# A change to a kernel

A Trainium2 kernel in raw Bass. Each change is traced through the code before it is run; then its result is given, and at the end why.

## The inputs

From the reference program:

~~~python
D_MODEL = 1024
BATCH = 1
SEQ = 256
DEPTH = 1
N_MEM = 256
D_MIX = D_MODEL
DN_HEADS = 4
DN_HEAD_DIM = 128
DN_WIDTH = DN_HEADS * DN_HEAD_DIM
CONV_WIDTH = 4
CHUNK = 64
S5_WIDTH = D_MIX - DN_WIDTH
S5_CH_PER_GROUP = 16
S5_GROUPS = S5_WIDTH // S5_CH_PER_GROUP
S5_STATE = 64
X_HEADS = 4
X_HEAD_DIM = D_MODEL // X_HEADS
D_FF = -(-8 * D_MODEL // (3 * 256)) * 256
EPS = 1e-6
OFF_Q = 0
OFF_K = OFF_Q + DN_WIDTH
OFF_V = OFF_K + DN_WIDTH
OFF_Z = OFF_V + DN_WIDTH
OFF_A = OFF_Z + DN_WIDTH
OFF_B = OFF_A + DN_HEADS
OFF_U = OFF_B + DN_HEADS
D_IN = OFF_U + S5_WIDTH
DEPTH_2 = 2
HEAD_DIM = 64
N_HEADS = D_MODEL // HEAD_DIM
N_SB_HEADS = N_HEADS // 2
N_MOBA_HEADS = N_HEADS - N_SB_HEADS
N_FOX_HEADS = N_HEADS
Q_BLOCK = 128
MOBA_BLOCK = 256
MOBA_TOPK = 3
ROPE_THETA = 10000.0
MEM_LEN = 256
XA_HEADS = 4
XA_HEAD_DIM = 64
XA_DIM = XA_HEADS * XA_HEAD_DIM
D_FF_2 = 2816
CONV_WIDTH_2 = 3
RMS_EPS = 1e-6
NEG_INF = -1e9
N_EVEN = (DEPTH_2 + 1) // 2
N_ODD = DEPTH_2 // 2
def setup_inputs(seed=0):
    out = dict(first_inputs(seed))
    for name, value in second_inputs(seed + 1).items():
        if name != "x":
            out[name + "_2"] = value
    return out
def setup_inputs(seed=0):
    import zlib
    import numpy as np
    out = dict(_drawn_inputs(seed))
    spreads = {}
    factors = {'norm_mix_g': 3.097,
     'dn_norm_g': 4.849,
     's5_a_re': 8.0,
     's5_a_im': 3.014,
     's5_b_re': 4.348,
     's5_b_im': 4.272,
     's5_c_re': 4.276,
     's5_c_im': 4.274,
     's5_log_dt': 3.15,
     's5_b_glu': 8.0,
     'norm_x_g': 8.0,
     'norm_mem_g': 8.0,
     'norm_ffn_g': 3.123,
     'norm_mix_g_2': 3.486,
     'norm_xa_g_2': 8.0,
     'norm_mem_g_2': 8.0,
     'norm_ffn_g_2': 2.951,
     'ffn_conv_b_2': 2.914,
     'final_norm_g_2': 2.791}
    for name, (base, spread) in spreads.items():
        noise = np.random.default_rng([zlib.crc32(name.encode()), seed]).standard_normal(out[name].shape)
        drawn = base * np.exp(spread * noise) if base else spread * noise
        out[name] = __import__('jax').numpy.asarray(drawn.astype(out[name].dtype))
    for name, factor in factors.items():
        out[name] = (out[name] * factor).astype(out[name].dtype)
    return out
~~~

## The kernel

This version passes the check below. Parts that the changes do not touch are left out, as marked.

~~~python
import itertools
from contextlib import ExitStack
import numpy as np
import concourse.bass as bass
from concourse import mybir
P = 128
T = 256
D = 1024
KD = D // P
TT = T // P
F32, F32R, BF16, I32 = mybir.dt.float32, mybir.dt.float32r, mybir.dt.bfloat16, mybir.dt.int32
ACT = mybir.ActivationFunctionType
# ... lines 13 to 15 left out
NF = 22
# ... lines 17 to 62 left out
SLOT = {x: s for s, x in enumerate(in_turn())}
ROW_OF = [ROW[name] + j for name, j in SLOT]
FIRST = {name: SLOT[name, 0] for name in ROW}
# ... lines 66 to 102 left out
NEXT_V = {"mx0": "ab_v", "mx1": "fox_v"}
# ... lines 104 to 147 left out
    half = 32
# ... lines 149 to 155 left out
class Signals:
    def __init__(self, nc, ctx, known):
        self.nc, self.ctx, self.known = nc, ctx, known
        self.sems, self.counts, self.events = {}, {}, {}
    def sem(self, label):
        if label not in self.sems:
            self.sems[label] = self.ctx.enter_context(self.nc.semaphore(label))
            self.counts[label] = 0
        return self.sems[label]
    def inc(self, label, *events, by=1):
        sem = self.sem(label)
        self.counts[label] += by
        for e in events:
            assert e not in self.events, e
            self.events[e] = (label, self.counts[label])
        return sem, by
    def at(self, event):
        if self.known is None:
            return self.sem("first_pass"), 1
        label, value = self.known[event]
        return self.sem(label), value
# ... lines 177 to 202 left out
def build(nc, io, known):
    with ExitStack() as ctx:
        sig = Signals(nc, ctx, known)
        inc, at, last = sig.inc, sig.at, sig.last
# ... lines 207 to 214 left out
        AH, AL = (A_PARTS[:, :, i, :] for i in range(2))
# ... lines 216 to 218 left out
        H = sb("h", [P, KD, T])
# ... lines 220 to 224 left out
        R, MR1, MR2 = (sb(n, [P, T])[:] for n in ("rstd", "mem_rstd1", "mem_rstd2"))
        RC = sb("rstd_cols", [P, 3, TT])
        SQ = sb("squares", [P, 2, T])
        SMALL = sb("small", [P, 512])
        ONES_D = sb("ones_d", [P, P])
# ... lines 230 to 232 left out
        PS = ctx.enter_context(nc.psum_tensor("banks", [P, 8, 512], F32))
        bank = [PS[:, i, :] for i in range(8)]
        def area(at_col, *shape):
            n = int(np.prod(shape))
            assert at_col + n <= ARENA_COLS, (at_col, n)
            v = ARENA[:, at_col:at_col + n]
            if len(shape) == 2:
                v = v.rearrange("p (a b) -> p a b", a=shape[0])
            if len(shape) == 3:
                v = v.rearrange("p (a b c) -> p a b c", a=shape[0], b=shape[1])
            return v
        def par(name, i=0, rows=slice(0, P), n=1):
            return PARS[rows, PAR[name] + i:PAR[name] + i + n]
        def con(name, w=None, at_=0, rows=slice(0, P)):
            c = CON[name] + at_
            return CONS[rows, c:c + w]
# ... lines 249 to 254 stand in the diff
        def sel(h, lo, n, w=P):
            return CONS[lo:lo + n, CON["ident"] + lo + h:CON["ident"] + lo + h + 1].to_broadcast([n, w])
# ... lines 257 to 262 left out
        A = (AH, AL)
# ... lines 264 to 306 left out
        GATE = sb("gates", [P, 2, T])
        SS = GATE[:, 0, :]
# ... lines 309 to 314 stand in the diff
        SBA = [area(7680 + 768 * i, 2, 384) for i in range(2)]
        SBM = [area(9216 + 768 * i, 2, 384) for i in range(2)]
# ... lines 317 to 334 left out
        def _(sp):
            sp.dma_start(PARS[:], io["pars"]).then_inc(*inc("pars_landed", "pars", by=16))
            sp.dma_start(H[:], io["x"]).then_inc(*inc("x_landed", "x", by=16))
            for s in range(SLOTS):
                if s == 2:
                    sp.dma_start(CONS[:], io["cons"]).then_inc(*inc("cons_landed", "cons", by=16))
                if s == 3:
                    sp.dma_start(BRE, io["b_re"]).then_inc(*inc("b_re_landed", "b_re", by=16))
                    sp.dma_start(BIM, io["b_im"]).then_inc(*inc("b_im_landed", "b_im", by=16))
                    sp.dma_start(CRE, io["c_re"]).then_inc(*inc("c_re_landed", "c_re", by=16))
                    sp.dma_start(CIM, io["c_im"]).then_inc(*inc("c_im_landed", "c_im", by=16))
                if s == 5:
                    sp.dma_start(MEM1, io["mem1"]).then_inc(*inc("mem1_landed", "mem1", by=16))
                    sp.dma_start(MEM2, io["mem2"]).then_inc(*inc("mem2_landed", "mem2", by=16))
                if s == FIRST["w_out"] + 6:
                    sp.wait_ge(*at(("o", 1)))
                    sp.dma_start(MEM2L, io["mem2"]).then_inc(*inc("mem2_again", "mem2l", by=16))
                if s == FIRST["ffn0"] + 8:
                    sp.wait_ge(*at(("h", "f0", 0)))
                    sp.dma_start(LATE, io["late"]).then_inc(*inc("late_landed", "late", by=16))
                    sp.dma_start(POSI, io["pos"].to_broadcast([P, T])).then_inc(*inc("pos_landed", "pos", by=16))
                if s >= RAW_SLOTS:
# ... lines 357 to 367 stand in the diff
            def acc_take(key):
                if ACC_BEFORE[key]:
# ... lines 370 to 412 left out
            def tok_slot(name, j, x, x_ready, sums=None, middle=None):
# ... lines 414 to 417 left out
                for b in range(8 * j // w, 8 * (j + 1) // w):
# ... lines 419 to 426 left out
                    for tt in range(TT):
                        out = acc((name, nh, tt))[:, 0:w * P]
                        cols = slice(tt * P, tt * P + P)
# ... lines 430 to 446 left out
            def rstd_cols(tag, src, b=bank[2]):
                pe.wait_ge(*at(("r", tag)))
                for tt in range(TT):
                    ins = tp(b[:, T + 32 * tt:T + 32 * tt + 32], src[0:32, tt * P:tt * P + P], ident[0:32, 0:32])
                ins.then_inc(*inc("sums_done", ("rc_ps", tag)))
# ... lines 452 to 551 left out
            def delta_y(l):
# ... lines 553 to 556 left out
                for n in range(8):
# ... lines 558 to 562 left out
                    elif l == 5:
                        for q in (0, 2):
                            ins = mm(b[BAND[q + 1], 32 * n:32 * n + 32], LT[BAND[q], n, 32 * q + 32:32 * q + 64],
                                     XC[BAND[q], n, :], start=True, stop=True, tile_position=(32 * q, 32 * q + 32),
                                     skip_group_check=True)
# ... lines 568 to 571 left out
            def delta_p(l):
# ... lines 573 to 585 left out
                for n in range(8):
                    if l == 5:
                        for q in (1, 3):
                            ins = mm(b[BAND[q - 1], 32 * n:32 * n + 32], Y5[BAND[q], n, :], XTC[BAND[q], n, :],
                                     start=True, stop=True, tile_position=(32 * q, 32 * q - 32),
                                     skip_group_check=True)
# ... lines 592 to 726 left out
            def x_turn(h):
# ... lines 728 to 732 left out
                ins.then_inc(*inc("turned_done", ("tp", "xa", h)))
# ... lines 734 to 753 left out
            late = lambda k: ("whole", "mem2l", k)
            fm("m_k1", 0, MEM2L, late, ahead_of={2: lambda: x_scores(3), 6: lambda: x_turn(2)})
# ... lines 756 to 769 stand in the diff
                        pe.wait_ge(*at(("row_scaled", tt, half)))
                        for m in range(4 * half, 4 * half + 4):
                            ins = tp(bank[4 * tt + m // 2][:, m % 2 * P:(m % 2 + 1) * P],
                                     VF[:, tt, m * P:(m + 1) * P], ident)
                            if m % 2:
                                ins.then_inc(*inc("turned_done", ("fin_turned", tt, m // 2)))
            def ffn(name, tag):
                s = FIRST[name]
                for f in range(NF + 1):
                    if f < NF:
                        for g in range(2):
                            out = acc_take((name, 2 * f + g))[:, 0:T]
                            slot_ready(s)
                            for k in range(KD):
# ... lines 784 to 791 left out
                                    ins = mm(out, w[1], BH[:, k, :], start=False, stop=k == KD - 1)
                                else:
# ... lines 794 to 821 stand in the diff
                        pe.wait_ge(*at((name, "rows_out", half, tt)))
                    for m in range(4 * half, 4 * half + 4):
                        for tt in range(TT):
                            ins = tp(bank[4 + m // 2][:, m % 2 * T + tt * P:m % 2 * T + (tt + 1) * P],
                                     VF[:, tt, m * P:(m + 1) * P], ident)
                        if m % 2:
                            ins.then_inc(*inc("turned_done", (name, "bank", m // 2)))
# ... lines 829 to 832 left out
            def pair_turn(tag, p):
# ... lines 834 to 837 left out
                ins.then_inc(*inc("turned_done", ("tp", tag, p)))
# ... lines 839 to 866 left out
            def sb_scores(p):
                pe.wait_ge(*at(("ab_q", "scaled", p)))
                pe.wait_ge(*at(("ab_k", "scaled", p)))
                if p == 0:
                    pe.wait_ge(*at(("rc", "mx0")))
                if p >= 2:
                    pe.wait_ge(*at(("sb_arg", p - 2)))
                for e, b in enumerate(pair_banks(p)):
                    mm(bank[b][:, 0:T], KF[HALF[e], p, 0:P], QF[HALF[e], p, :], start=True, stop=True,
                       skip_group_check=True)
                for e, b in enumerate(pair_banks(p)):
                    ins = mm(bank[b][:, T:T + P], KF[HALF[e], p, P:T], QF[HALF[e], p, P:T], start=False, stop=True,
                             skip_group_check=True)
                ins.then_inc(*inc("scores_done", ("s", "sb", p)))
            def sb_cum(p):
                pe.wait_ge(*at(("sb_sp", p)))
                for e, b in enumerate(pair_banks(p)):
                    M = SBM[p % 2][:, e, :]
                    mm(bank[b][:, 0:T], con("n_tri", P), M[:, 0:T], start=False, stop=True, skip_group_check=True)
                    mm(bank[b][:, P:T], con("n_ones", P), M[:, T:T + P], start=False, stop=True,
                       skip_group_check=True)
                    ins = mm(bank[b][:, T:T + P], con("n_tri", P), M[:, T:T + P], start=False, stop=True,
                             skip_group_check=True)
# ... lines 890 to 959 left out
            def memory_attention(l):
# ... lines 961 to 970 left out
                for h in range(4):
# ... lines 972 to 978 left out
                    ins.then_inc(*inc("turned_done", ("tp", tag, h)))
# ... lines 980 to 996 left out
            def fox_scores(p):
# ... lines 998 to 1005 left out
                for e, b in enumerate(pair_banks(p)):
                    pick = FOX_SEL[0:96, 2 * p + e:2 * p + e + 1]
                    for tt in range(TT):
                        out = bank[b][:, tt * P:tt * P + (tt + 1) * P]
                        mm(out, CB[0:96, 0, tt * P:(tt + 1) * P], pick.to_broadcast([96, (tt + 1) * P]),
                           start=False, stop=False, skip_group_check=True)
                        mm(out, pick.to_broadcast([96, P]), CB[0:96, 1, 0:(tt + 1) * P],
                           start=False, stop=False, skip_group_check=True)
                    ins = mask(b)
# ... lines 1015 to 1023 stand in the diff
                if u < 16:
# ... lines 1025 to 1032 stand in the diff
                    pair_turn("fox", FOX_TURN_AT[u])
                if u in FOX_VALUES_AT:
                    p = FOX_VALUES_AT[u]
                    pair_values("fox", p, ("pt", "fox", p), turned[p])
            residual("fox_o", B, lambda k: ("att_in", "fox", k), ahead_of={4: lambda: last_values("fox", "fox")})
            for m in range(2):
                fm("m_q1", m, A, lambda k: ("a_lo", "xa1", k), whole_sum="xa1")
# ... lines 1040 to 1043 left out
        def _(act):
            do = nc.scalar.activation
            done = [0]
            def ahead(s):
                while done[0] < ready_by(s):
                    n = SPLIT[done[0]]
                    act.wait_ge(*at(("w_raw", n)))
                    if done[0] >= SPLIT_SLOTS:
                        act.wait_ge(*at(("slot", SPLIT[done[0] - SPLIT_SLOTS])))
                    do(WHI[:, ring(n), :], RAW[:, n % RAW_SLOTS, :], ACT.Copy).then_inc(
                        *inc("w_hi_made", ("w_hi", n)))
                    done[0] += 1
            def ln_exp():
                act.preload_act_table_set("natural_log_exp_and_others")
            def silu_set():
                act.preload_act_table_set("silu_and_others")
            def square(tag, m, src, ready, scale=1.0):
# ... lines 1061 to 1065 left out
                do(dst, src, ACT.Square, scale=scale).then_inc(*inc("squares", ("sq", tag, m)))
            def hi(tag, m, x, src, ready, after=None, key="a_hi"):
# ... lines 1068 to 1070 left out
                do(x[0][:, m, :], src, ACT.Copy).then_inc(*inc("input_hi", (key, tag, m)))
            def hi_gained(tag, m, x, src, g, ready):
                act.wait_ge(*at(ready))
                do(x[0][:, m, :], src, ACT.Copy, scale=par(g, m)).then_inc(*inc("input_hi", ("a_hi", tag, m)))
            def rstd(tag, dst, src=None, label=None):
                act.wait_ge(*at(("sum", tag, KD - 1)))
                eps = con("eps", 1, rows=HALF[0]) if label else eps_c
                label = label or tag
                do(dst, bank[2][:, 0:T] if src is None else src, ACT.Ln, bias=eps).then_inc(*inc("rstd", ("r_ln", label)))
                act.wait_ge(*at(("r_ln", label)))
                do(dst, dst, ACT.Exp, scale=-0.5).then_inc(*inc("rstd", ("r", label)))
            def step(ins):
                ins.then_inc(*inc("scalar_step"))
                act.wait_ge(*last("scalar_step"))
            def s5_trig():
# ... lines 1086 to 1090 left out
                do(SMALL[:, 128:144], SMALL[:, 96:112], ACT.Sin, scale=-SIN_2PI, bias=par("half_pi")).then_inc(
# ... lines 1092 to 1094 left out
            do(SMALL[:, 0:16], par("log_dt", n=16), ACT.Exp).then_inc(*inc("s5_act", "s5_dt"))
            do(SMALL[0:4, 504:505], par("a_log", rows=slice(0, 4)), ACT.Exp).then_inc(*inc("s5_act", "exp_a_log"))
# ... lines 1097 to 1136 left out
            def tok_out(name, nh, dst, i, tts=range(TT)):
                w = min(SHAPE[name][1], 4) * P
                for tt in tts:
                    act.wait_ge(*at((name, nh, tt)))
                    do(dst[:, tt, nh * w:(nh + 1) * w], acc((name, nh, tt))[:, 0:w], ACT.Copy,
                       scale=RC[:, i, tt:tt + 1]).then_inc(
# ... lines 1143 to 1204 left out
            def delta_rhs():
                for half in range(2):
# ... lines 1207 to 1209 left out
                    for i in range(4):
                        h, c = 2 * half + i // 2, i % 2
                        ins = do(RHS[:, 2 * h + c, :], b[:, i * P:(i + 1) * P], ACT.Copy,
                                 scale=SMALL[:, 420 + 8 * c + 4 + h:420 + 8 * c + 5 + h])
                    ins.then_inc(*inc("delta_act", ("rhs", half), ("free", ("vt", half))))
                act.wait_ge(*at("kt"))
                for h in range(4):
                    ins = do(KDEC[:, h, :], turn["kt"][0][:, h * P:(h + 1) * P], ACT.Copy,
                             scale=SMALL[:, 436 + h:437 + h])
                ins.then_inc(*inc("delta_act", "kdec", ("free", "kt")))
            def glu_out(m):
                act.wait_ge(*at(("glu", m)))
                do(SG[:, m, :], acc(("glu", m))[:, 0:T], ACT.Sigmoid,
                   bias=par("b_glu", m)).then_inc(*inc("delta_act", ("sg", m), ("acc", ("glu", m))))
# ... lines 1224 to 1322 left out
            def exps(tag, h, key, o, dst, src):
                act.wait_ge(*at(("max", tag, key)))
                for tt in range(TT):
                    ins = do(dst[tt], src[tt], ACT.Exp, bias=SMALL[:, o + 2 * tt + h:o + 2 * tt + h + 1],
                             accum_out=SMALL[:, o + 4 + 2 * tt + h:o + 5 + 2 * tt + h])
# ... lines 1328 to 1347 left out
            def pair_exps(tag, p):
                if p >= 2 and (tag == "fox" or p >= 6):
                    act.wait_ge(*at(("tp", tag, p - 2)))
# ... lines 1351 to 1354 left out
            def pair_turned(tag, p):
                act.wait_ge(*at(("tp", tag, p)))
# ... lines 1357 to 1359 left out
                do(turned[p], PS[:, b:b + 2, 0:384], ACT.Copy).then_inc(*inc("probs_turned", ("pt", tag, p)))
# ... lines 1361 to 1365 left out
            def memory_turned(tag, h):
                act.wait_ge(*at(("tp", tag, h)))
                do(MPROBT[h // 2][:, h % 2, :, :], bank[2 + h].rearrange("p (a b) -> p a b", a=2), ACT.Copy).then_inc(
                    *inc("probs_turned", ("pt", tag, h)))
            def memory_attention(tag):
# ... lines 1371 to 1378 left out
                if tag == "xa0":
                    for tt in range(TT):
                        act.wait_ge(*at(("m_v1", 0, tt)))
                        do(VM[:, 1, tt, :], acc(("m_v1", 0, tt))[:, 0:T], ACT.Copy, scale=RC[:, 2, tt:tt + 1]).then_inc(
# ... lines 1383 to 1404 left out
            def rope_angles():
                act.wait_ge(*at("rope_arg"))
                do(SIN, RT, ACT.Sin).then_inc(*inc("rope_act", "sin"))
# ... lines 1408 to 1413 stand in the diff
                    silu_set()
                for f in range(NF + 1):
                    if f < NF:
                        for g in range(2):
                            ahead(s)
                            s += 1
                            if conv is not None:
# ... lines 1421 to 1423 left out
                                do(FC[:, 2 * (f % 2) + g, :], FS[:, 2 * (f % 3) + g, :], ACT.Identity,
                                   scale=par(f"cw{conv}", 88 + g * NF + f), bias=par(f"cb{conv}", g * NF + f)).then_inc(
# ... lines 1426 to 1439 left out
                    if f < NF:
                        if name == "ffn0" and f == 12:
                            rope_angles()
                        act.wait_ge(*at(("fa", tag, f)))
                        if f >= 3:
# ... lines 1445 to 1459 stand in the diff
                    do(VF[:, 0, 512 * half:512 * (half + 1)], bank[4 + 2 * half], ACT.Copy).then_inc(
                        *inc("ffn_rows", (name, "rows_out", half, 0)))
                for m in range(KD):
                    if g_next:
                        hi_gained(tag_next, m, A, H[:, m, :], g_next, ("h", tag_next, m))
                    square(tag_next, m, H[:, m, :], ("h", tag_next, m))
                    if tag_next in NEXT_V and m in (3, 5, 7):
# ... lines 1467 to 1477 left out
            do(second, second, ACT.Ln, bias=con("eps", 1, rows=HALF[0])).then_inc(*inc("rstd", "mx0_ln"))
            act.wait_ge(*at("mx0_ln"))
            do(second, second, ACT.Exp, scale=-0.5).then_inc(*inc("rstd", "mx0_second"))
            def sb_logs(p):
# ... lines 1482 to 1487 left out
                do(a, a, ACT.Exp, scale=-1.0).then_inc(*inc("sb_act"))
                act.wait_ge(*last("sb_act"))
                do(a, a, ACT.Ln, bias=one_c).then_inc(*inc("sb_act", ("sb_ln", p)))
            def sb_weights(p):
                act.wait_ge(*at(("sb_arg", p)))
                do(SBA[p % 2], SBA[p % 2], ACT.Exp).then_inc(*inc("sb_act", ("sb_a", p)))
            for u in range(20):
                ahead(SLOT[unit("ab", u)])
                if u == 2:
                    act.wait_ge(*at(("rc", "mx0")))
# ... lines 1498 to 1522 left out
            do(CK[0:96, :], CK[0:96, :], ACT.Exp, scale=-1.0).then_inc(*inc("rope_act"))
            act.wait_ge(*last("rope_act"))
            do(CK[0:96, :], CK[0:96, :], ACT.Ln, bias=one_c[0:96, :]).then_inc(*inc("rope_act", "fox_ln"))
            for u in range(1, 20):
                ahead(SLOT[unit("fox", u)])
                if u == 2:
                    act.wait_ge(*at(("rc", "mx1")))
# ... lines 1530 to 1536 left out
            tok_out("fox_v", 1, VF, 0, (0,))
# ... lines 1538 to 1540 left out
            plain("m_q1")
            memory_attention("xa1")
            residual("m_o1", "f2", "g2_ffn1")
# ... lines 1544 to 1569 stand in the diff
            done = [0]
            def ahead(s):
                while done[0] < ready_by(s):
                    n = SPLIT[done[0]]
                    if not lo_on_pool(n):
                        dve.wait_ge(*at(("w_hi", n)))
                        v.tensor_tensor(WLO[:, ring(n), :], RAW[:, n % RAW_SLOTS, :],
                                        WHI[:, ring(n), :].bitcast(F32), ALU.subtract).then_inc(
                            *inc("w_lo_made", ("w_lo", n)))
                    done[0] += 1
            def step(ins, *events, label="vector_step"):
                ins.then_inc(*inc(label, *events))
                dve.wait_ge(*last(label))
            def lo_gained(tag, m, x, src, g):
                dve.wait_ge(*at(("a_hi", tag, m)))
                v.scalar_tensor_tensor(x[1][:, m, :], src, par(g, m), x[0][:, m, :].bitcast(F32),
                                       ALU.mult, ALU.subtract).then_inc(*inc("input_lo", ("a_lo", tag, m)))
# ... lines 1587 to 1590 left out
            v.memset(ONES_D[:], 1.0 / D).then_inc(*inc("vector_step", "ones"))
# ... lines 1592 to 1608 left out
            for m in range(KD):
                v.tensor_scalar(XG[:, m, :], H[:, m, :], par("g_mix", m), None, ALU.mult).then_inc(
# ... lines 1611 to 1618 left out
            v.tensor_tensor(SQM[:, 0, :], SQM[:, 0, :], SQM[:, 1, :], ALU.add).then_inc(
# ... lines 1620 to 1728 left out
            def cols(tag, i, b=bank[2]):
                dve.wait_ge(*at(("rc_ps", tag)))
                v.tensor_copy(RC[:, i, :], b[:, T:T + 64].rearrange("p (a b) -> p a b", a=2)[:, :, 0]).then_inc(
                    *inc("rstd_cols", ("rc", tag)))
# ... lines 1733 to 2034 left out
            def v_out(block_):
                name = f"{block_}_v"
                dve.wait_ge(*at((name, 1, 1)))
                v.tensor_scalar(VF[:, 1, 512:1024], acc((name, 1, 1)), RC[:, 0, 1:2], None, ALU.mult).then_inc(
# ... lines 2039 to 2048 left out
            for u in range(1, KD + 1):
# ... lines 2050 to 2054 left out
                if u < KD:
                    ahead(FIRST["x_q"] + u)
# ... lines 2057 to 2059 left out
            x_norm(3)
            scaled("m_k1", 0, KM[:, 1, 0, :], MR2[:])
            x_lo(2)
# ... lines 2063 to 2068 stand in the diff
                dve.wait_ge(*at(("r", tag)))
                for f in range(NF + 1):
                    if f < NF:
                        for g in range(2):
# ... lines 2073 to 2079 left out
                            if conv is None:
                                step(v.tensor_reduce(x, acc(t).rearrange("p (h t) -> p t h", h=2), AX.X, ALU.add), ("acc", t),
                                     label="ffn_halves")
                                v.tensor_tensor(x, x, R[:], ALU.mult).then_inc(*inc("ffn_scaled", ("fs", tag, f, g)))
                            else:
                                v.tensor_tensor(x, acc(t)[:, 0:T], R[:], ALU.mult).then_inc(
# ... lines 2086 to 2116 left out
                    if f < NF:
                        dve.wait_ge(*at(("act_hi", tag, f)))
                        x, place = act_ring(name, f)
                        v.tensor_tensor(x[1][:, place, :], FA[:, f % 2, :], x[0][:, place, :].bitcast(F32),
                                        ALU.subtract).then_inc(*inc("ffn_act_lo", ("act_lo", tag, f)))
# ... lines 2122 to 2127 stand in the diff
                    v.tensor_copy(VF[:, 1, 512 * half:512 * (half + 1)], bank[5 + 2 * half]).then_inc(
                        *inc("ffn_rows_dve", (name, "rows_out", half, 1)))
                for m in range(KD):
                    if m % 2 == 0:
                        dve.wait_ge(*at((name, "bank", m // 2)))
                    step(v.tensor_tensor(H[:, m, :], H[:, m, :], bank[4 + m // 2][:, m % 2 * T:m % 2 * T + T], ALU.add),
                         ("h", tag_next, m), label="h_made")
# ... lines 2135 to 2159 left out
            dve.wait_ge(*at(("sum", "mx0", KD - 1)))
# ... lines 2161 to 2196 left out
            for u in range(1, 20):
# ... lines 2198 to 2218 left out
                if 1 <= u <= 8:
                    step(v.scalar_tensor_tensor(H[:, u - 1, :], H[:, u - 1, :], par("g_fin", u - 1), MR1,
                                                ALU.mult, ALU.mult), label="h_made")
# ... lines 2222 to 2224 left out
            residual("ab_o", "xa0", "g2_xa0")
            plain("m_q0", QF, "xa0", 0.125)
# ... lines 2227 to 2234 stand in the diff
            step(v.tensor_scalar(CQ[0:96, :], CQ[0:96, :], par("fox_b", rows=slice(0, 96)), None, ALU.add), "fox_x")
            ahead(SLOT["fox_f", 0])
            ahead(SLOT[unit("fox", 0)])
# ... lines 2238 to 2244 left out
                v.tensor_copy(FOX_SEL[r, :], CONS[r, CON["ident"] + 32 * i:CON["ident"] + 32 * i + 16])
# ... lines 2246 to 2251 left out
            step(v.tensor_scalar(CB[0:96, 1, :], CB[0:96, 0, :], -1.0, None, ALU.mult), "fox_c")
            ahead(SLOT[unit("fox", 1)])
# ... lines 2254 to 2261 stand in the diff
                    pair_max("fox", FOX_SCORES_AT[u - 1])
                ahead(SLOT[unit("fox", u)])
# ... lines 2264 to 2270 left out
            memory_attention("xa1")
            residual("m_o1", "f2", "g2_ffn1")
# ... lines 2273 to 2297 stand in the diff
            def step(ins, *events):
                ins.then_inc(*inc("pool_step", *events))
                pool.wait_ge(*last("pool_step"))
# ... lines 2301 to 2303 left out
            a_re, a_im = par("a_re", n=16), par("a_im", n=16)
# ... lines 2305 to 2343 left out
            for m in range(1, KD):
                for i, tag in enumerate(("mem2", "mem1")):
                    pool.wait_ge(*at(("sq", tag, m)))
                    if m > 1:
                        pool.wait_ge(*at(("ssq", tag, m - 1)))
                    g.tensor_tensor(MEM_SQ[:, i, :], MEM_SQ[:, i, :], SQ[:, sq_slot(tag, m), :], ALU.add).then_inc(
                        *inc("mem_squares_summed", ("ssq", tag, m)))
# ... lines 2351 to 2353 left out
            def square_sum(tag, m):
                pool.wait_ge(*at(("sq", tag, m)))
                if m > 1:
# ... lines 2357 to 2363 stand in the diff
                        square_sum(sums_before[n], m)
                lo_part(n)
        return sig.events
def delta_banks(bank):
    steps = [("l2", i) for i in range(4)] + [("gb", 0), ("gb", 1), "g_cols", "b_cols", ("bb", 0), ("bb", 1)]
    for half in range(2):
# ... lines 2370 to 2443 left out
def kernel(**inputs):
# ... lines 2445 to 2456 left out
    parts = [
# ... lines 2458 to 2471 left out
    def put(name, x, rows=P):
# ... lines 2473 to 2508 left out
    def built(known):
        nc = bacc.Bacc("TRN2", target_bir_lowering=False, num_devices=1)
        io = {n: nc.dram_tensor(f"in_{n}", x.shape, mybir.dt.from_np(x.dtype), kind="ExternalInput").ap()
              for n, x in arrays.items()}
        io["out"] = nc.dram_tensor("out_h", (P, KD, T), F32, kind="ExternalOutput").ap()
        return nc, build(nc, io, known)
    _, events = built(None)
# ... lines 2516 to 2519 left out
~~~

## The check

Each version is built for the chip and then run in the instruction-level simulator with its race detector on. The run must end, and the outputs must be finite and agree with the reference within bounds. A version can fail by a data race, a semaphore race, a deadlock, NaN or inf, wrong values, a read of memory that it has not written, or a refusal by the build. The simulator fills memory that was never written with NaN and refuses most reads of bytes that still belong to an earlier tile.

## Change 1, to the kernel above

~~~diff
--- before.py
+++ after.py
@@ -249,6 +249,7 @@
         HALF = (slice(0, 64), slice(64, 128))
         G_FIN2 = SMALL[:, 484:492]
         ROW_SMALL = SMALL[:, 0:16]
+        BY_ROWS = ("ffn1", "ffn2")
         FIN_BOTH = [area(15488, 7, P)[:, i, :] for i in range(7)] + [area(18432, P)]
         ident = con("ident", P)
         eps_c, one_c, half_pi_c = con("eps", 1), con("one", 1), con("half_pi", 1)
@@ -309,6 +310,8 @@
         O_RSTD = [ORN[:, 0, :], ORN[:, 1, :], GATE[:, 0, :], GATE[:, 1, :]]
         QF, KF, VF = area(0, KD, T), area(2048, KD, T), area(4096, TT, D)
         SQM = area(0, KD, T)
+        RDIAG = area(0, 2, P)
+        ROW_SQ = area(256, D)
         XPROB = area(6144, 2, 2, T)
         XPROBT = area(7168, 2, 2, T)
         PROB = [area(6144 + 768 * i, 2, 384) for i in range(2)]
@@ -357,11 +360,12 @@
                     sp.wait_ge(*at(("slot" if whole(s - RAW_SLOTS) else "w_lo", s - RAW_SLOTS)))
                 sp.dma_start(RAW[:, s % RAW_SLOTS, :], io_w[ROW_OF[s]]).then_inc(
                     *inc(f"w_landed{s % RAW_SLOTS}", ("w_raw", s), by=16))
-            for c in range(4):
-                m = slice(2 * c, 2 * c + 2)
-                sp.wait_ge(*at(("out", c)))
-                sp.dma_start(io["out"][:, m, :], H[:, m, :]).then_inc(*inc("out_stored", ("stored", c), by=16))
-            sp.wait_ge(*at(("stored", 3)))
+            for tt in range(TT):
+                for c in (0, 2, 1, 3):
+                    m, t = slice(2 * c, 2 * c + 2), slice(tt * P, (tt + 1) * P)
+                    sp.wait_ge(*at(("out", tt, c)))
+                    sp.dma_start(io["out"][:, m, t], H[:, m, t]).then_inc(*inc("out_stored", ("stored", tt, c), by=16))
+            sp.wait_ge(*at(("stored", 1, 3)))
         @block.tensor
         def _(pe):
             mm, tp = nc.tensor.matmul, nc.tensor.transpose
@@ -756,14 +760,24 @@
             x_values(2)
             fm("m_k1", 1, MEM2L, late, ahead_of={2: lambda: x_turn(3), 6: lambda: x_values(3)})
             residual("x_o", A, lambda k: ("att_in", "xa", k))
-            def rows_of_h():
-                pe.wait_ge(*at(("h", "f2", KD - 1)))
+            def rows_of_h(name, tag):
+                pe.wait_ge(*at(("h", tag, KD - 1)))
                 for half in range(2):
                     for tt in range(TT):
                         for k in range(4):
                             ins = tp(bank[4 + 2 * half + tt][:, k * P:(k + 1) * P],
                                      H[:, 4 * half + k, tt * P:(tt + 1) * P], ident)
-                        ins.then_inc(*inc("turned_done", ("h_rows", half, tt)))
+                        ins.then_inc(*inc("turned_done", ("h_rows", name, half, tt)))
+            def rows_to_tiles(name):
+                for half in range(2):
+                    for tt in range(TT):
+                        pe.wait_ge(*at(("row_sum", name, tt, half)))
+                    for m in range(4 * half, 4 * half + 4):
+                        for tt in range(TT):
+                            ins = tp(bank[4 + m // 2][:, m % 2 * T + tt * P:m % 2 * T + (tt + 1) * P],
+                                     VF[:, tt, m * P:(m + 1) * P], ident)
+                        if m % 2:
+                            ins.then_inc(*inc("turned_done", (name, "bank", m // 2)))
             def rows_turned():
                 for tt in range(TT):
                     for half in range(2):
@@ -794,28 +808,32 @@
                                     ins = three(out, blocks(s, k), pair(A, k), k == 0, k == KD - 1)
                             ins.then_inc(*inc("product_done", ("slot", s), (name, f, g)))
                             s += 1
-                            if name == "ffn2" and f == 0 and g == 0:
-                                rows_of_h()
+                            if name in BY_ROWS and f == 0 and g == 0:
+                                rows_of_h(name, tag)
                             if f == 0 and g == 0 and tag not in SUMMED_BY_POOL:
                                 whole_mean_square(tag)
                     for d in down_after(f):
                         slot_ready(s)
                         pe.wait_ge(*at(("act_lo", tag, d)))
-                        by_token = name == "ffn2" and f == NF
-                        for half, tt in ((0, 0), (1, 0), (0, 1), (1, 1)) if by_token else ((0, 0), (0, 1), (1, 0), (1, 1)):
-                            if name == "ffn2" and d == 0:
-                                pe.wait_ge(*at(("h_rows_out", half, tt)))
+                        by_rows = name in BY_ROWS and f == NF
+                        for half, tt in ((0, 0), (1, 0), (0, 1), (1, 1)) if name == "ffn2" and f == NF else \
+                                ((0, 0), (0, 1), (1, 0), (1, 1)):
+                            if name in BY_ROWS and d == 0:
+                                pe.wait_ge(*at(("h_rows_out", name, half, tt)))
                             ins = three(bank[4 + 2 * half + tt], blocks(s, 4 * half, 4),
                                         pair(*act_ring(name, d), slice(tt * P, (tt + 1) * P)), d == 0, f == NF, weights_move=True)
-                            if by_token and (half, tt) != (1, 1):
+                            if by_rows and (half, tt) != (1, 1):
                                 ins.then_inc(*inc("product_done", (name, "row", tt, half)))
-                            if f == NF and not by_token and (half, tt) == (0, 1):
+                            if f == NF and not by_rows and (half, tt) == (0, 1):
                                 ins.then_inc(*inc("product_done", (name, "rows", 0)))
                         ins.then_inc(*inc("product_done", ("slot", s), (name, "down", d),
-                                          *([(name, "row", 1, 1) if by_token else (name, "rows", 1)] if f == NF else [])))
+                                          *([(name, "row", 1, 1) if by_rows else (name, "rows", 1)] if f == NF else [])))
                         s += 1
                 if name == "ffn2":
                     rows_turned()
+                    return
+                if name in BY_ROWS:
+                    rows_to_tiles(name)
                     return
                 for half in range(2):
                     for tt in range(TT):
@@ -1015,9 +1033,13 @@
                 ins.then_inc(*inc("scores_done", ("s", "fox", p)))
             for j in range(4):
                 tok_slot("fox_v", j, A, lambda k: ("a_lo", "mx1", k))
-            pe.wait_ge(*at(("ssq", "mx1", KD - 1)))
-            mm(bank[2][:, 0:T], ONES_D[:], SQM[:, 0, :], start=True, stop=True).then_inc(
-                *inc("sums_done", ("sum", "mx1", KD - 1)))
+            pe.wait_ge(*at("mx1_diag"))
+            for tt in range(TT):
+                ins = mm(bank[2][:, tt * P:(tt + 1) * P], ONES_D[:], RDIAG[:, tt, :], start=tt == 0, stop=True,
+                         skip_group_check=True)
+            ins.then_inc(*inc("sums_done", "mx1_r_ps"))
+            pe.wait_ge(*at(("h_back", 2)))
+            pe.wait_ge(*at(("h_back", 3)))
             fm("fox_f", 0, A, lambda k: ("a_lo", "mx1", k))
             for u in range(20):
                 name, m = unit("fox", u)
@@ -1025,8 +1047,6 @@
                     fm(name, m, A, lambda k: ("a_lo", "mx1", k))
                 else:
                     tok_slot(name, m, A, lambda k: ("a_lo", "mx1", k))
-                if u == 1:
-                    rstd_cols("mx1", R)
                 if u in FOX_SCORES_AT:
                     fox_scores(FOX_SCORES_AT[u])
                 if u in FOX_TURN_AT:
@@ -1408,6 +1428,20 @@
                 do(COS, RT, ACT.Abs).then_inc(*inc("rope_act"))
                 act.wait_ge(*last("rope_act"))
                 do(COS, COS, ACT.Sin, scale=-1.0, bias=half_pi_c).then_inc(*inc("rope_act", "cos"))
+            def row_stats(name, tt, out, *events):
+                parts = (0, 1) if tt == 0 else (1,)
+                for half in parts:
+                    act.wait_ge(*at(("row_sum", name, tt, half)))
+                    c = 2 * tt + half
+                    cols = slice(512 * half, 512 * (half + 1)) if tt == 0 else slice(0, D)
+                    step(do(ROW_SQ[:, 0:cols.stop - cols.start], VF[:, tt, cols],
+                            ACT.Square, scale=1.0 / 32, accum_out=ROW_SMALL[:, c:c + 1]))
+                    if tt == 0 and half == 0:
+                        do(ROW_SMALL[:, 4:5], ROW_SMALL[:, c:c + 1], ACT.Identity, bias=eps_c).then_inc(*inc("scalar_step"))
+                step(do(ROW_SMALL[:, 6 + tt:7 + tt], ROW_SMALL[:, 2 * tt + 1:2 * tt + 2], ACT.Ln,
+                        bias=ROW_SMALL[:, 4:5] if tt == 0 else eps_c))
+                do(out, ROW_SMALL[:, 6 + tt:7 + tt], ACT.Exp, scale=-0.5).then_inc(
+                    *inc("rstd", ("r_row", name, tt), *events))
             def ffn(name, tag, tag_next, g_next, conv=None):
                 s = FIRST[name]
                 if conv is None:
@@ -1445,15 +1479,31 @@
                             act.wait_ge(*at((name, "down", f - 3)))
                         x, place = act_ring(name, f)
                         do(x[0][:, place, :], FA[:, f % 2, :], ACT.Copy).then_inc(*inc("ffn_act_hi", ("act_hi", tag, f)))
-                    if name == "ffn2" and f == 0:
+                    if name in BY_ROWS and f == 0:
                         for half in range(2):
                             for tt in range(TT):
-                                act.wait_ge(*at(("h_rows", half, tt)))
+                                act.wait_ge(*at(("h_rows", name, half, tt)))
                                 do(VF[:, tt, 512 * half:512 * (half + 1)], bank[4 + 2 * half + tt], ACT.Copy).then_inc(
-                                    *inc("ffn_rows", ("h_rows_out", half, tt)))
+                                    *inc("ffn_rows", ("h_rows_out", name, half, tt)))
                     if f == NF - 1:
                         ahead(s - 1)
                 if name == "ffn2":
+                    return
+                if name in BY_ROWS:
+                    v0 = SLOT[NEXT_V[tag_next], 0]
+                    for m in range(KD):
+                        if m in (0, 4):
+                            act.wait_ge(*at((name, "bank", m // 2)))
+                            do(H[:, m:m + 2, :].rearrange("p a b -> p (a b)"), bank[4 + m // 2], ACT.Copy).then_inc(
+                                *inc("h_back", ("h_back", m // 2)))
+                        hi_gained(tag_next, m, A, H[:, m, :], g_next, ("h_back", m // 2))
+                        if m == 3:
+                            ahead(v0)
+                    ahead(v0 + 2)
+                    ln_exp()
+                    for tt in range(TT):
+                        row_stats(name, tt, RC[:, 0, tt:tt + 1], *([("rc", tag_next)] if tt else []))
+                    ahead(v0 + 3)
                     return
                 for half in range(2):
                     act.wait_ge(*at((name, "rows", half)))
@@ -1544,26 +1594,14 @@
             ffn("ffn2", "f2", "fin2", None, conv=1)
             ln_exp()
             for tt in range(TT):
-                for half in range(2):
-                    act.wait_ge(*at(("row_sum", tt, half)))
-                    c = 2 * tt + half
-                    step(do(SQM[:, 2 * c:2 * c + 2, :].rearrange("p a b -> p (a b)"), VF[:, tt, 512 * half:512 * (half + 1)],
-                            ACT.Square, scale=1.0 / 32, accum_out=ROW_SMALL[:, c:c + 1]))
-                    if half == 0:
-                        do(ROW_SMALL[:, 4 + tt:5 + tt], ROW_SMALL[:, c:c + 1], ACT.Identity, bias=eps_c).then_inc(
-                            *inc("scalar_step"))
-                step(do(ROW_SMALL[:, 6 + tt:7 + tt], ROW_SMALL[:, 2 * tt + 1:2 * tt + 2], ACT.Ln,
-                        bias=ROW_SMALL[:, 4 + tt:5 + tt]))
-                do(ROW_SMALL[:, 8 + tt:9 + tt], ROW_SMALL[:, 6 + tt:7 + tt], ACT.Exp, scale=-0.5).then_inc(
-                    *inc("rstd", ("r_row", tt)))
+                row_stats("ffn2", tt, ROW_SMALL[:, 8 + tt:9 + tt])
             for tt in range(TT):
                 for c in (1, 3):
                     act.wait_ge(*at(("fin_turned", tt, c)))
                     for m in (2 * c, 2 * c + 1):
                         ins = do(H[:, m, tt * P:(tt + 1) * P], bank[4 * tt + c][:, m % 2 * P:(m % 2 + 1) * P],
                                  ACT.Copy, scale=par("g2_fin", m))
-                    if tt == 1:
-                        ins.then_inc(*inc("out_made", ("out", c)))
+                    ins.then_inc(*inc("out_made", ("out", tt, c)))
         @block.vector
         def _(dve):
             v = nc.vector
@@ -2063,6 +2101,11 @@
             x_lo(3)
             scaled("m_k1", 1, KM[:, 1, 1, :], MR2[:])
             residual("x_o", "f0", "g_ffn")
+            def row_add(name, tt, half):
+                dve.wait_ge(*at((name, "row", tt, half)))
+                row = VF[:, tt, 512 * half:512 * (half + 1)]
+                v.tensor_tensor(row, row, bank[4 + 2 * half + tt], ALU.add).then_inc(
+                    *inc("h_made", ("row_sum", name, tt, half)))
             def ffn(name, tag, tag_next, g_next, conv=None):
                 s = FIRST[name]
                 ahead(s)
@@ -2122,6 +2165,23 @@
                     if f == NF - 1:
                         ahead(s - 1)
                 if name == "ffn2":
+                    return
+                if name in BY_ROWS:
+                    for half in range(2):
+                        for tt in range(TT):
+                            row_add(name, tt, half)
+                    for m in range(KD):
+                        if m in (0, 4):
+                            c = m // 2 + 1
+                            dve.wait_ge(*at((name, "bank", c)))
+                            v.tensor_copy(H[:, 2 * c:2 * c + 2, :].rearrange("p a b -> p (a b)"), bank[4 + c]).then_inc(
+                                *inc("h_back_dve", ("h_back", c)))
+                            if m == 4:
+                                ahead(s)
+                        lo_gained(tag_next, m, A, H[:, m, :], g_next)
+                        if m == 1:
+                            ahead(s - 1)
+                    ahead(SLOT[NEXT_V[tag_next], 2])
                     return
                 for half in range(2):
                     dve.wait_ge(*at((name, "rows", half)))
@@ -2227,8 +2287,13 @@
             memory_attention("xa0")
             residual("m_o0", "f1", "g2_ffn0")
             ffn("ffn1", "f1", "mx1", "g2_mix1", conv=0)
+            dve.wait_ge(*at(("rc", "mx1")))
+            for tt in range(TT):
+                ins = v.tensor_scalar(RDIAG[:, tt, :], ident, RC[:, 0, tt:tt + 1], float(D), ALU.mult, ALU.mult)
+            ins.then_inc(*inc("mx1_r", "mx1_diag"))
             ahead(SLOT["fox_v", 3])
-            dve.wait_ge(*at(("r", "mx1")))
+            dve.wait_ge(*at("mx1_r_ps"))
+            step(v.tensor_copy(R[:], bank[2][:, 0:T]), ("r", "mx1"))
             dve.wait_ge(*at(("fox_f", 0)))
             step(v.tensor_tensor(CQ[0:96, :], acc(("fox_f", 0))[0:96, 0:T], R[0:96, :], ALU.mult),
                  ("acc", ("fox_f", 0)))
@@ -2254,8 +2319,6 @@
             for u in range(2, 20):
                 if u <= 16:
                     q_or_k("fox", u - 1)
-                if u == 2:
-                    cols("mx1", 0)
                 if u - 2 in FOX_SCORES_AT:
                     pair_norm("fox", FOX_SCORES_AT[u - 2])
                 if u - 1 in FOX_SCORES_AT:
@@ -2273,25 +2336,24 @@
             ffn("ffn2", "f2", "fin2", None, conv=1)
             for tt in range(TT):
                 for half in range(2):
-                    dve.wait_ge(*at(("ffn2", "row", tt, half)))
-                    row = VF[:, tt, 512 * half:512 * (half + 1)]
-                    step(v.tensor_tensor(row, row, bank[4 + 2 * half + tt], ALU.add), ("row_sum", tt, half),
-                         label="h_made")
-            for tt in range(TT):
-                dve.wait_ge(*at(("r_row", tt)))
+                    row_add("ffn2", tt, half)
+            def scale_rows(tt):
+                dve.wait_ge(*at(("r_row", "ffn2", tt)))
                 for half in range(2):
                     row = VF[:, tt, 512 * half:512 * (half + 1)]
                     v.tensor_scalar(row, row, ROW_SMALL[:, 8 + tt:9 + tt], None, ALU.mult).then_inc(
                         *inc("h_made", ("row_scaled", tt, half)))
+            def out_tiles(tt, c):
+                dve.wait_ge(*at(("fin_turned", tt, c)))
+                for m in (2 * c, 2 * c + 1):
+                    ins = v.tensor_scalar(H[:, m, tt * P:(tt + 1) * P],
+                                          bank[4 * tt + c][:, m % 2 * P:(m % 2 + 1) * P],
+                                          par("g2_fin", m), None, ALU.mult)
+                ins.then_inc(*inc("h_made", ("out", tt, c)))
             for tt in range(TT):
+                scale_rows(tt)
                 for c in (0, 2):
-                    dve.wait_ge(*at(("fin_turned", tt, c)))
-                    for m in (2 * c, 2 * c + 1):
-                        ins = v.tensor_scalar(H[:, m, tt * P:(tt + 1) * P],
-                                              bank[4 * tt + c][:, m % 2 * P:(m % 2 + 1) * P],
-                                              par("g2_fin", m), None, ALU.mult)
-                    if tt == 1:
-                        ins.then_inc(*inc("h_made", ("out", c)))
+                    out_tiles(tt, c)
         @block.gpsimd
         def _(pool):
             g = nc.gpsimd
@@ -2357,7 +2419,7 @@
                     pool.wait_ge(*at(("ssq", tag, m - 1)))
                 to, more = (SS, SQ[:, sq_slot(tag, m), :]) if tag in SUMMED else (SQM[:, 0, :], SQM[:, m, :])
                 g.tensor_tensor(to, to, more, ALU.add).then_inc(*inc("pool_squares_summed", ("ssq", tag, m)))
-            sums_before = {FIRST["ffn1"]: "f1", SLOT["fox_v", 0]: "mx1", FIRST["ffn2"]: "f2"}
+            sums_before = {FIRST["ffn1"]: "f1", FIRST["ffn2"]: "f2"}
             for n in SPLIT:
                 if n in sums_before:
                     for m in range(1, KD):
~~~

### Trace

1. Hunks in the diff's order.
   - New name `BY_ROWS`.
   - Arena views `RDIAG` (columns 0 to 256) and `ROW_SQ` (256 to 1280).
   - SP stores `out` in eight pieces per (tt, c).
   - PE: `rows_of_h(name, tag)`, a new `rows_to_tiles`, and `ffn1` taking the row route on banks 4 to 7.
   - PE before `fox_f`: the mx1 mean-square product becomes two products on `RDIAG` into bank 2, plus waits on `h_back`; `rstd_cols("mx1", R)` goes.
   - ACT: `row_stats`, the `f == 0` copies into `VF`, and an `ffn1` tail writing `H`, `A` and `RC`; the final stage uses `row_stats`.
   - DVE: `row_add`, an `ffn1` tail, `RDIAG`, a copy into `R`, no `cols("mx1", 0)`, and a reordered end.
   - Pool: no mx1 squares.

2. Rows of H in `ffn1`. `rows_of_h` waits `("h", "f1", 7)`, then transposes into banks 4 to 7. ACT copies each bank to `VF` after `("h_rows", "ffn1", half, tt)`. Can the first down product overwrite a bank too early? With d = 0, PE waits `("h_rows_out", name, half, tt)` before each of the four banks, so ACT's read precedes the write. `VF` was already written in the old `ffn1` tail, but now it is live through the whole FFN. The lines placing `act_ring`, `FS` and `FA` are left out, and no printed line places any of them over 4096 to 6144.

3. Final down. For f = 22 the order is (half, tt) = (0,0), (0,1), (1,0), (1,1). The first three increment `("ffn1", "row", tt, half)`, and the slot's last instruction carries `("row", 1, 1)`. All four names exist exactly once. `row_add` waits for each and adds bank 4, 5, 6, 7 in that order, with one PSUM input and one SBUF input.

4. `rows_to_tiles` writes banks 4 and 5 for m = 0 to 3, and 6 and 7 for m = 4 to 7. Could a transpose collide with `row_add` reading the same bank? For half 0, PE waits `row_sum` of both tt, covering banks 4 and 5; half 1 covers 6 and 7. DVE may read bank 6 while PE writes bank 4, but those are different banks, which the Trainium skill's PSUM page allows. At m = 3 the columns are 256 + 128·tt of bank 5, inside 512.

5. Reading back. ACT copies bank 4 (m = 0) and bank 6 (m = 4) to `H`, labels `h_back` 0 and 2. DVE copies banks 5 and 7, events 1 and 3 under `h_back_dve`. Do the two engines wait in a ring? ACT at m = 2 needs event 1, which DVE issues before its first `lo_gained`. ACT at m = 6 needs event 3, which DVE issues after `a_lo` 3 and before `ahead(s)`. ACT itself waits for no `a_lo`, so it reaches each `a_hi`. ACT's `ahead(v0)` stands at m = 3, before DVE's later needs, and `ahead(v0 + 2)` comes after m = 7. The ring depth `SPLIT_SLOTS` is not printed.

6. Same-engine reads. ACT's `hi_gained` waits `h_back`, so its own copy is complete. DVE's `lo_gained` at m = 2 reads what DVE copied; it waits `a_hi` 2, which ACT issued after `h_back` 1. That closes the chain that a DRAIN alone does not give.

7. `row_stats`, tt = 0: half 0 squares into `ROW_SQ` 0 to 512 with accumulator column 0 and a `step`. Identity then writes column 4 = sum + eps, incrementing without a wait. Half 1 fills column 1, and its `step` waits on the latest count, which includes Identity's increment. Ln reads columns 1 and 4: the complete mean square, since (x/32)² sums to sum/1024. tt = 1 runs only half 1, c = 3, over `VF[:, 1, 0:1024]`. Is half 0 of that row ready? `row_sum` (1, 0) is an earlier increment of the same `h_made` semaphore by DVE; in both FFN orders it precedes (1, 1), and the skill's PSUM page calls that queue strict FIFO. Ln then uses column 3 with `eps_c`; correct.

8. `RC[:, 0, tt]` is written by the Exp; tt = 1 carries `("rc", "mx1")`, a later count on ACT's `rstd` than tt = 0. The old producer of that event, `cols("mx1", 0)`, is removed, so the uniqueness assert holds. `("r", "mx1")` now comes from DVE. Its former ACT producer is in lines not printed; an `ffn` tail skipped by the new `return` fits, and no printed line makes it twice.

9. Broadcast. `RDIAG` = ident · r · 1024 and `ONES_D` = 1/1024, so the product gives r_t in every partition. The first product has start true, the second false on columns 128 to 256. By the skill's PSUM page the first clears the bank's bits, so the second overwrites rather than adds. DVE copies to `R` under `step`, then scales `fox_f`. The early `rc` no longer shows that bank 2 has been read; would fox scores overwrite it? They consume `QF`, whose scaling is DVE work needing `R`, after the copy. The wait itself is in left-out lines; `sb_scores` prints its counterpart.

10. Arena overlap: `RDIAG` and `ROW_SQ` lie under `QF`. Fox q writes follow `mx1_r_ps` on DVE, and `ROW_SQ` ended before `rc`. Previous `QF` use for xa0 ended with xa0's scores. The removed `ssq` wait also covered banks 4 to 7 before `fox_f`; the two added `h_back` waits and the `a_lo` chain restate that.

11. Progress around fox_v: PE needs slots 0 to 3 before `mx1_diag`. DVE makes the diagonal, then `ahead(SLOT["fox_v", 3])`, and only then waits `mx1_r_ps`. ACT's `ahead(v0 + 3)` follows `row_stats`, which needs no fox_v product. No ring appears.

12. The end: DVE scales row tile 0, then emits c = 0 and 2, then tile 1. PE's `rows_turned` goes tt 0 then 1 into banks 0 to 3 and 4 to 7. Banks 4 to 7 were read by `row_add` before `row_scaled` of tt = 1. ACT finishes both statistics first. Each of the eight `out` events has one producer; the last store's wait is the full 8 · 16 = 128 on `out_stored`.

13. Weighing: no printed line gives a certain fault. The riskiest new access is PE's bank 2 product and DVE's read after an `rc` that comes early. It closes on `dve.wait_ge(*at("mx1_r_ps"))` and the scaling that follows it. Remaining doubt sits in unprinted layouts and ring depths. The forecast is that the version passes.

Verdict before the run: it passes the check (chance of passing: 80 in 100).

### Result

The version passed the check.

## Why change 1 passed

A near version failed with a data race:

~~~text
PsumBankConflict: PSUM bank conflict (core 0): DVE READ(banks) and the earlier Activation READ(banks) both use PSUM bank 4, partitions 0-31, and nothing orders them: the earlier instruction is Activation instruction #720 and engine DVE is only synchronized with Activation instructions through #719.
Prior Instruction I-11668 : ACT Activation out=[dt.float32r@a_parts_set+512:[[4096, 128], [1, 256]]] in=[dt.float32@banks_set+2304:[[4096, 128], [1, 256]], 0, dt.float32@pars_set+49:[[581, 128], [1, 1]], 0] func=ActivationFunctionType.Copy  update:S[input_hi]++1
[cut]
~~~

From that version to this one:

~~~diff
--- before.py
+++ after.py
@@ -1039,4 +1039,5 @@
                          skip_group_check=True)
             ins.then_inc(*inc("sums_done", "mx1_r_ps"))
+            pe.wait_ge(*at(("h_back", 2)))
             pe.wait_ge(*at(("h_back", 3)))
             fm("fox_f", 0, A, lambda k: ("a_lo", "mx1", k))
@@ -1492,14 +1493,11 @@
                     v0 = SLOT[NEXT_V[tag_next], 0]
                     for m in range(KD):
-                        if m % 2 == 0:
+                        if m in (0, 4):
                             act.wait_ge(*at((name, "bank", m // 2)))
-                        do(A[0][:, m, :], bank[4 + m // 2][:, m % 2 * T:m % 2 * T + T], ACT.Copy,
-                           scale=par(g_next, m)).then_inc(*inc("input_hi", ("a_hi", tag_next, m)))
+                            do(H[:, m:m + 2, :].rearrange("p a b -> p (a b)"), bank[4 + m // 2], ACT.Copy).then_inc(
+                                *inc("h_back", ("h_back", m // 2)))
+                        hi_gained(tag_next, m, A, H[:, m, :], g_next, ("h_back", m // 2))
                         if m == 3:
                             ahead(v0)
-                    ahead(v0 + 1)
-                    for c in range(4):
-                        do(H[:, 2 * c:2 * c + 2, :].rearrange("p a b -> p (a b)"), bank[4 + c], ACT.Copy).then_inc(
-                            *inc("h_back", ("h_back", c)))
                     ahead(v0 + 2)
                     ln_exp()
@@ -2174,7 +2172,14 @@
                             row_add(name, tt, half)
                     for m in range(KD):
-                        lo_gained(tag_next, m, A, bank[4 + m // 2][:, m % 2 * T:m % 2 * T + T], g_next)
-                        if m in (1, 3):
-                            ahead(s - 1 + m // 2)
+                        if m in (0, 4):
+                            c = m // 2 + 1
+                            dve.wait_ge(*at((name, "bank", c)))
+                            v.tensor_copy(H[:, 2 * c:2 * c + 2, :].rearrange("p a b -> p (a b)"), bank[4 + c]).then_inc(
+                                *inc("h_back_dve", ("h_back", c)))
+                            if m == 4:
+                                ahead(s)
+                        lo_gained(tag_next, m, A, H[:, m, :], g_next)
+                        if m == 1:
+                            ahead(s - 1)
                     ahead(SLOT[NEXT_V[tag_next], 2])
                     return
~~~

The easiest place to break was banks 4 to 7 after `rows_to_tiles`, when ACT and DVE both build `A` from them. The rule, from the message and the Trainium skill's PSUM page alike: two engines may not use one bank and quadrant unordered, two reads included.

The near version had ACT read `bank[4 + m // 2]` for each `a_hi`, while DVE's `lo_gained` read the same bank. The printed ACT instruction reads `banks_set+2304`, that is 4·512 + 256: bank 4, m = 1. DVE, ordered only through #719, met #720. The DVE line is cut from the message; likely it is `lo_gained` for m = 0, released by `a_hi` 0 while ACT went on to m = 1.

Here one engine empties each bank. ACT copies banks 4 and 6 under `if m in (0, 4):`; DVE copies 5 and 7 with `c = m // 2 + 1`. Then `hi_gained(tag_next, m, A, H[:, m, :], g_next, ("h_back", m // 2))` and `lo_gained(tag_next, m, A, H[:, m, :], g_next)` both read `H` in SBUF.

Each copy waits for its own `(name, "bank", …)` event. The copies now count on two labels, so PE waits `h_back` 2 and 3, the last copy of each engine, before `fox_f`.

The trace in hindsight. Step 5 carries the deciding facts: ACT copies banks 4 and 6, DVE banks 5 and 7. It asked them only about a ring of waits, not about two engines reading one bank; step 4 tested PE against DVE alone. Step 13 named bank 2 as riskiest, so the near version's fault was passed over. Step 6 does order the reads of `H`, and step 10 notes both `h_back` waits.

Steps 2, 5, 8, 9 and 10 leaned on left-out lines: ring layouts, `SPLIT_SLOTS`, the old producer of `("r", "mx1")`, the fox score waits and xa0's use of `QF`. The pass settles these for the simulator; the chip was not run.

To carry over. When a change lets ACT and DVE both consume a PSUM bank that PE has just filled, check for each bank that one engine reads it or that a wait orders the two reads, because unordered reads conflict too.
